# A change to a kernel

A Trainium2 kernel in raw Bass. Each change is traced through the code before it is run; then its result is given, and at the end why.

## The inputs

From the reference program:

~~~python
D_MODEL = 1024
BATCH = 1
SEQ = 256
DEPTH = 2
HEAD_DIM = 64
A_GROUPS = 4
A_GROUP_CH = 128
A_WIDTH = A_GROUPS * A_GROUP_CH
CHUNK = 128
DILATED_PATTERNS = ((128, 1), (512, 4), (2048, 16))
B_HEADS_PER_GROUP = 4
B_HEADS = len(DILATED_PATTERNS) * B_HEADS_PER_GROUP
B_WIDTH = B_HEADS * HEAD_DIM
B_OUT = B_HEADS_PER_GROUP * HEAD_DIM
BLOCK = 128
ROPE_THETA = 500000.0
ROPE_DIMS = HEAD_DIM // 4
C_HEADS = 8
C_WIDTH = C_HEADS * HEAD_DIM
W_LORA = 64
A_LORA = 64
V_LORA = 32
G_LORA = 128
RWKV_GN_EPS = HEAD_DIM * 1e-5
IN_SPLIT_WIDTHS = (A_WIDTH, A_WIDTH, B_WIDTH, B_WIDTH, B_WIDTH, C_WIDTH, C_WIDTH, C_WIDTH)
IN_COLS = 2 * A_WIDTH + 3 * B_WIDTH + 3 * C_WIDTH
N_BRANCHES = 3
N_GROUPS = 4
EXPERTS_PER_GROUP = 4
N_EXPERTS = N_GROUPS * EXPERTS_PER_GROUP
EXPERT_FF = 512
TOP_K_IN_GROUP = 2
RMS_EPS = 1e-6
LN_EPS = 1e-5
kernel_name = 'hybrid_gated_mixers_hier_moe'
~~~

The reference program's inputs, by name, type and shape:

~~~text
x: float32 [1, 256, 1024]
positions: int32 [1, 256]
norm_mix_g: float32 [2, 1024]
w_in: float32 [2, 1024, 4864]
gmlp_ln_g: float32 [2, 512]
gmlp_ln_b: float32 [2, 512]
gmlp_ws: float32 [2, 4, 128, 128]
gmlp_bs: float32 [2, 4, 128]
rwkv_mu_rkv: float32 [2, 3, 512]
rwkv_mu_wag: float32 [2, 3, 1024]
rwkv_w0: float32 [2, 512]
rwkv_w1: float32 [2, 1024, 64]
rwkv_w2: float32 [2, 64, 512]
rwkv_a0: float32 [2, 512]
rwkv_a1: float32 [2, 1024, 64]
rwkv_a2: float32 [2, 64, 512]
rwkv_g1: float32 [2, 1024, 128]
rwkv_g2: float32 [2, 128, 512]
rwkv_k_k: float32 [2, 512]
rwkv_k_a: float32 [2, 512]
rwkv_r_k: float32 [2, 8, 64]
rwkv_ln_w: float32 [2, 512]
rwkv_ln_b: float32 [2, 512]
rwkv_mu_v: float32 [1, 1024]
rwkv_v0: float32 [1, 512]
rwkv_v1: float32 [1, 1024, 32]
rwkv_v2: float32 [1, 32, 512]
w_branch_a: float32 [2, 512, 1024]
w_branch_b: float32 [2, 256, 1024]
w_branch_c: float32 [2, 512, 1024]
w_gate: float32 [2, 1024, 3072]
b_gate: float32 [2, 3072]
w_out: float32 [2, 1024, 1024]
norm_ffn_g: float32 [2, 1024]
router_group_w: float32 [2, 1024, 4]
router_group_b: float32 [2, 4]
router_expert_w: float32 [2, 1024, 16]
router_expert_b: float32 [2, 16]
expert_w_gate: float32 [2, 16, 1024, 512]
expert_w_up: float32 [2, 16, 1024, 512]
expert_w_down: float32 [2, 16, 512, 1024]
final_norm_g: float32 [1024]
~~~

## The kernel

This version passes the check below. Parts that the changes do not touch are left out, as marked.

~~~python
from contextlib import ExitStack
import numpy as np
import concourse.bass as bass
from concourse import mybir
F32 = mybir.dt.float32
F32R = mybir.dt.float32r
I32 = mybir.dt.int32
ACT = mybir.ActivationFunctionType
ALU = mybir.AluOpType
AX_X = mybir.AxisListType.X
P = 128
S = 256
NT = S // P
D = 1024
KC = D // P
W = 512
# ... lines 17 to 23 left out
NG = 4
EPG = 4
# ... lines 26 to 34 left out
def constants():
# ... lines 36 to 56 left out
    rows = []
# ... lines 58 to 89 left out
SEGMENTS = [(0, 0), (1, 0), (0, 1), (2, 0), (1, 1), (0, 2), (2, 1), (1, 2), (0, 3), (2, 2), (1, 3), (2, 3)]
# ... lines 91 to 115 left out
def lo_counts(q):
    return (q + 2) // 3, q - (q + 2) // 3
CHUNK_BLOCKS = (len(REST) - 3, len(REST) - 2)
# ... lines 119 to 128 stand in the diff
        landed = [0] * (2 * RING)
        pieces = lo_p = lo_v = raw = 0
        n = 0
        freed = [None] * RING
        for layer in range(LAYERS):
            rows, blocks, branches, first = [], [], [], pieces
            for kind, arg, np_ in LOADS:
# ... lines 136 to 153 left out
                rows.append(row)
            self.loads.append(rows)
# ... lines 156 to 158 left out
            self.experts.append(dict(slots=slots, landed=list(landed), pieces=pieces, lo_p=lo_p, lo_v=lo_v,
                                     first=first))
            for k in range(2 * RING):
                landed[k] += 16 * 4 * (NG + 1)
            pieces += EXPERT_PIECES * (NG + 1)
            self.piece_at += [None] * (EXPERT_PIECES * (NG + 1))
            lo_p += lo_counts(EXPERT_PIECES)[0] * (NG + 1)
            lo_v += lo_counts(EXPERT_PIECES)[1] * (NG + 1)
            freed = [[("lo_p", lo_p), ("lo_v", lo_v)]] * RING
PLAN = Plan()
# ... lines 169 to 173 left out
def hybrid_moe_kernel(nc, a):
    ctx = ExitStack()
    with ctx:
        def sb(name, shape, dt=F32):
            return ctx.enter_context(nc.sbuf_tensor(name, shape, dt))
        def sem(name):
            return ctx.enter_context(nc.semaphore(name))
        x = sb("x_res", [P, NT, D])
        hTh = sb("hTh", [P, KC, S], F32R)
        hTl = sb("hTl", [P, KC, S], F32R)
        ring = sb("ring", [P, RING, LOAD])
        wh = sb("wh", [P, HL, PIECE], F32R)
        wl = sb("wl", [P, HL, PIECE], F32R)
        proj = sb("proj", [P, NT, PCOLS])
        tab = sb("tab", [P, TABLE.shape[1]])
# ... lines 189 to 199 stand in the diff
        tmp2 = sb("tmp2", [P, W])
        tmp = [lw[:, 0, :], lw[:, 1, :], tmp2[:]]
        bc = sb("bc", [P, 6, W])
# ... lines 203 to 208 left out
        rw = sb("rw", [P, KC, 20])
# ... lines 210 to 214 left out
        PS = ctx.enter_context(nc.psum_tensor("PS", [P, 8, W], F32))
# ... lines 216 to 219 left out
        def view(at, *shape, of=arena):
            n = int(np.prod(shape))
            v = of[:, at:at + n]
            if len(shape) == 1:
                return v
            names = "abcd"[:len(shape)]
            return v.rearrange(f"p ({' '.join(names)}) -> p {' '.join(names)}",
                               **{k: s for k, s in zip(names[1:], shape[1:])})
        h_nat = view(0, NT, D)
        dhT = view(0, KC, S)
        mix = [view(2048, KC, S), view(4096, KC, S)]
        loraT = [view(6144 + 256 * m, S) for m in range(4)]
        hT = view(7168, KC, S)
        v_gate = view(2048, NT, W)
        v_old = view(0, NT, W)
        exps = [[view(4096 + 1536 * t + W * i, W) for i in range(3)] for t in range(NT)]
        SCb, SCk = view(0, CH, 2, P), view(2048, CH, 2, P)
        X, XT = view(4096, CH, P), view(5120, CH, P)
        Yl = view(6144, CH, P)
        bT, kT_c = view(6144, 4, P), view(6656, 4, P)
        Nl = [view(7168, CH, P), view(8192, CH, P)]
        qT, kT = view(0, 6, S), view(1536, 6, S)
        prob = [view(3072, 768), view(3840, 768)]
        probT = [view(4608, 6, P), view(5376, 6, P)]
        ws = view(6144, AG, P)
        wsT = view(6656, AG, P)
        yb = view(7168, NT, 256)
        vn = view(7680, W)
        yT_hi = [view(0, 4, S, of=arena_r), view(1024, 2, S, of=arena_r), view(1536, 4, S, of=arena_r)]
        yT_lo = [view(4608, 4, S, of=arena_r), view(7680, 2, S, of=arena_r), view(5632, 4, S, of=arena_r)]
        merged = view(2560, NT, D)
        gate = [proj[:, :, R0:R0 + W], proj[:, :, CK0:CK0 + W], proj[:, :, CV0:CV0 + W], aa, gg, view(6656, NT, W)]
        hT_router = view(2048, KC, S)
        hid = [view(2048, W), view(2560, W)]
# ... lines 254 to 259 stand in the diff
        def side_of(v, k, side):
            return v.rearrange("p (a b r) -> p a b r", b=2, r=2 ** k)[:, :, side, :]
        def side_of_heads(v, k, side):
            return v.rearrange("p h (a b r) -> p h a b r", b=2, r=2 ** k)[:, :, :, side, :]
        at_experts = []
        def raw_piece(ex, q):
            r = raw_slot(ring, proj, ex["slots"][q // 2 % (2 * RING)])
# ... lines 267 to 282 left out
        weight = small[:, 80:84]
        place = small[:, 84:86]
        inside = small[:, 86:96].rearrange("p (t b) -> p t b", t=NT)
# ... lines 286 to 290 left out
        bank_full = [sem(f"bank_full{b}") for b in range(8)]
        bank_read = [sem(f"bank_read{b}") for b in range(8)]
# ... lines 293 to 303 left out
        pick_ready = sem("pick_ready")
        own_ready = sem("own_ready")
# ... lines 306 to 311 stand in the diff
        hidTh_ready = sem("hidTh_ready")
        mTh_ready = sem("mTh_ready")
# ... lines 314 to 332 left out
        hnat_ready = sem("hnat_ready")
        hT_v = sem("hT_v")
        hT_a = sem("hT_a")
# ... lines 336 to 386 left out
        def _(sp):
            sp.dma_start(x[:], a["x"].rearrange("b (t p) d -> p (b t) d", p=P)).then_inc(x_in, 16)
            sp.dma_start(tab[:, 0:FIRST_COLS], a["table"][:, 0:FIRST_COLS]).then_inc(const_in, 16)
            def rows(layer):
                if layer == 0:
                    sp.wait_ge(rows_clear, 1)
                for r0, n, src in ((0, 8, a["norm_mix_g"][layer].rearrange("(r p) -> r p", p=P)),
                                   (8, 24, a["rwkv_mu_wag"][layer].rearrange("m (r p) -> (m r) p", p=P)),
                                   (32, 8, a["rwkv_mu_v"][0].rearrange("(r p) -> r p", p=P)),
                                   (40, 8, a["norm_ffn_g"][layer].rearrange("(r p) -> r p", p=P)),
                                   (48, 4, a["gmlp_bs"][layer])):
                    sp.dma_start(vec_rows[r0:r0 + n, :], src).then_inc(rows_in, 16)
                for r0, n, src in ((0, 6, a["b_gate"][layer].rearrange("(r n) -> r n", n=W)),
                                   (6, 1, a["rwkv_w0"][layer:layer + 1]),
                                   (7, 1, a["rwkv_a0"][layer:layer + 1]),
                                   (8, 1, a["rwkv_v0"][0:1])):
                    sp.dma_start(bias_rows[r0:r0 + n, :], src).then_inc(rows_in, 16)
                sp.dma_start(bias_rows[9:10, 0:4], a["router_group_b"][layer:layer + 1]).then_inc(rows_in, 16)
                sp.dma_start(bias_rows[9:10, 4:20], a["router_expert_b"][layer:layer + 1]).then_inc(rows_in, 16)
# ... lines 406 to 414 left out
            def load(layer, row):
                kind, arg, slot = row["kind"], row["arg"], row["slot"]
                for name, value in row["wait"] or ():
                    sp.wait_ge(stream[name], value)
# ... lines 419 to 443 left out
            def expert_loads(layer, i, group, first):
                ex = PLAN.experts[layer]
                n_p, n_v = lo_counts(EXPERT_PIECES)
                start = group * (EPG * D * W)
                for m in range(EXPERT_LOADS):
                    k = m % (2 * RING)
                    which, e = SEGMENTS[m // 2]
# ... lines 451 to 468 left out
                    sp.dma_start(dst, src.rearrange("(c p n) -> p c n", p=P, n=n)).then_inc(landed[ex["slots"][k]], 16)
            rows(0)
            for layer in range(LAYERS):
# ... lines 472 to 494 left out
                ex = PLAN.experts[layer]
                sp.wait_ge(lo_p, ex["lo_p"])
# ... lines 497 to 510 left out
                largest, which = counts(sp)
# ... lines 512 to 523 left out
        def _(pool):
            def lo(layer, p):
                slot, _, i = PLAN.piece_at[p]
                pool.wait_ge(hi_ready, p + 1)
                pool.tensor_tensor(wl[:, p % HL, :], ring[:, slot, i * PIECE:(i + 1) * PIECE],
                                   wh[:, p % HL, :].bitcast(F32), ALU.subtract).then_inc(lo_p, 1)
            def expert_lo(layer, i):
                ex = PLAN.experts[layer]
                for q in range(EXPERT_PIECES):
                    if q % 3 == 0:
                        k = (ex["pieces"] + q) % HL
                        pool.wait_ge(hi_ready, i * EXPERT_PIECES + (ex["pieces"] + q + 1))
                        pool.tensor_tensor(pieces_of(wl[:, k, :], q), raw_piece(ex, q),
                                           pieces_of(wh[:, k, :].bitcast(F32), q), ALU.subtract).then_inc(lo_p, 1)
            for layer in range(LAYERS):
                blocks = PLAN.blocks[layer]
# ... lines 540 to 544 left out
                for c in range(NT):
# ... lines 546 to 550 left out
                    for k in range(LEVELS):
# ... lines 552 to 556 left out
                        m = tab[:, at:at + P].unsqueeze(1).to_broadcast([P, CH, P])
                        pool.tensor_tensor(Nl[k % 2], SCb[:, :, 0, :], m, ALU.mult).then_inc(n_ready, 1)
                    for p in range(p1 + 2, p1 + 4):
# ... lines 560 to 565 stand in the diff
                largest, _ = counts(pool)
                with pool.If(largest > P):
                    expert_lo(layer, NG)
# ... lines 569 to 572 left out
        def _(pe):
            jobs, fulls = [0] * 8, [0] * 8
            raw = [0]
            def open_bank(b):
                if jobs[b]:
                    pe.wait_ge(bank_read[b], jobs[b])
            def close_bank(b, mm):
                mm.then_inc(bank_full[b], 1)
                jobs[b] += 1
                fulls[b] += 1
            def raw_load(layer, n):
                row = PLAN.loads[layer][n]
                pe.wait_ge(landed[row["slot"]], row["landed"])
                return ring[:, row["slot"], :]
            def transposes(bank, srcs):
                open_bank(bank)
                for i, s in enumerate(srcs):
                    n = s.shape[0]
                    mm = pe.transpose(PS[:, bank, i * P:i * P + n], s, ident[0:n, 0:n])
                close_bank(bank, mm)
            def norm_transposes(n, kind):
                for i, bank in enumerate((2, 4, 3, 5)):
                    if i % 2 == 0:
                        pe.wait_ge(hnat_ready, 2 * (n - 1) + i // 2 + 1)
                        if kind == "mix":
                            pe.wait_ge(hnat_a, n + i // 2)
                    transposes(bank, [h_nat[:, t, (2 * i + j) * P:(2 * i + j + 1) * P] for j in range(2)
                                      for t in range(NT)])
            def add_bias(out, row, n):
                return pe.matmul(out, selector[:, row:row + 1].to_broadcast([64, P]), bias_parts[:, 0:n],
                                 start=False, stop=True)
            def dense_piece(layer, blk, j, banks=(0, 1), bias=None, tiles=range(NT), branch=None):
# ... lines 605 to 612 left out
                ex = PLAN.experts[layer]
                pe.wait_ge(lo_p, ex["lo_p"] - (ex["pieces"] - 1 - p))
# ... lines 615 to 641 left out
            def raw_done(n=1):
                pe.drain().then_inc(raw_used, n)
            pe.wait_ge(const_in, 16)
            for layer in range(LAYERS):
# ... lines 646 to 705 left out
                for c in range(NT):
# ... lines 707 to 713 left out
                    for half in range(2):
                        for b, lhs, i in ((4, bT, 0), (5, bT, 1), (6, kT_c, 0), (7, kT_c, 1)):
                            rows = slice(64 * i, 64 * i + 64)
# ... lines 717 to 803 left out
                def attend_scores(job):
                    head, t = job // NT, job % NT
                    n = (t + 1) * P
                    for gr in range(3):
                        hh = gr * BHG + head
                        rows, q = slice(64 * (hh % 2), 64 * (hh % 2) + 64), hh // 2
# ... lines 810 to 862 left out
                for br in range(3):
                    if br:
                        dense(layer, gates[br + 3], bias=br + 3)
                    for half in range(2):
                        _, p0, p1 = PLAN.branches[layer][2 * br + half]
# ... lines 868 to 873 left out
                pe.wait_ge(bank_read[2], jobs[2])
                pe.wait_ge(bank_read[3], jobs[3])
# ... lines 876 to 878 left out
                pe.wait_ge(hT_v, 3 * layer + 3)
                pe.wait_ge(hT_a, 2 * layer + 2)
                for t in range(NT):
                    b = 6 + t
                    open_bank(b)
                    for c in range(KC):
# ... lines 885 to 888 left out
                    close_bank(b, add_bias(PS[:, b, 0:20], 9, 20))
                pe.wait_ge(g_ready, layer + 1)
                open_bank(4)
                pe.matmul(PS[:, 4, 0:4], const("low_strict"), hot[:, 0, :], start=True, stop=True)
                pe.matmul(PS[:, 4, 4:8], const("ones"), hot[:, 0, :], start=True, stop=False)
                pe.matmul(PS[:, 4, 4:8], const("low_strict"), hot[:, 1, :], start=False, stop=True)
# ... lines 895 to 904 stand in the diff
                    for t in range(NT):
                        mm = pe.matmul(PS[:, b, 0:EPG], pick01[:, t, :], own[:, t, :],
# ... lines 907 to 918 stand in the diff
                def signal(ins, s):
                    ins.then_inc(s, 1)
                    tally[s.name] = (s, tally.get(s.name, (s, 0))[1] + 1)
                def group_tile(i, more):
                    def wait_bank(b, n):
                        pe.wait_ge(bank_read[b], i * TILE_JOBS[b] + (base[b] + n))
                    def turn_hidden(e):
                        pe.wait_ge(bank_read[4], i * TILE_JOBS[4] + (base[4] + e + 1))
                        wait_bank(1, e)
                        for c in range(4):
# ... lines 929 to 953 stand in the diff
                            q = 4 * s + r
                            n_p, n_v = lo_counts(q + 1)
                            if q % 3 == 0:
                                pe.wait_ge(lo_p, i * lo_counts(EXPERT_PIECES)[0] + (ex["lo_p"] + n_p))
                            else:
                                pe.wait_ge(lo_v, i * lo_counts(EXPERT_PIECES)[1] + (ex["lo_v"] + n_v))
                            k = (ex["pieces"] + q) % HL
                            h_ = wh[:, k, :].rearrange("p (c n) -> p c n", c=2)
                            l_ = wl[:, k, :].rearrange("p (c n) -> p c n", c=2)
                            if which < 2:
                                b, n = ((0, e), (4, e))[which]
# ... lines 965 to 970 left out
                            for j in range(2):
                                if which < 2:
                                    xh, xl = xTh[:, 2 * r + j, :], xTl[:, 2 * r + j, :]
# ... lines 974 to 981 left out
                            signal(mm, piece_used)
                            if which == 0 and r == 1 and e:
                                turn_hidden(e - 1)
                    for half in range(2):
# ... lines 986 to 992 stand in the diff
                    group_tile(i, True)
                largest, _ = counts(pe)
                tally.clear()
                with pe.If(largest > P):
                    group_tile(NG, False)
# ... lines 998 to 1001 left out
                for b in range(8):
                    jobs[b] += NG * TILE_JOBS[b] + LAST_JOBS[b]
                    fulls[b] += NG * TILE_FULL[b] + LAST_FULL[b]
        @block.scalar
        def _(act):
# ... lines 1007 to 1009 left out
            def take(b):
                taken[b] += 1
                act.wait_ge(bank_full[b], taken[b])
            def give(b):
                act.sem_inc(bank_read[b], 1)
            def step(ins):
                steps[0] += 1
                ins.then_inc(a_step, 1)
                act.wait_ge(a_step, steps[0])
            def evac(b, out, func=ACT.Copy, signal=None, n=W, rows=P, scale=1.0, pat=None, piece=None):
                if piece is None:
                    take(b)
                else:
                    act.wait_ge(piece_used, piece)
                src = PS[0:rows, b, 0:n]
                step(act.activation(out, src if pat is None else src.rearrange(*pat[0], **pat[1]), func, scale=scale))
                give(b)
                if signal is not None:
                    act.sem_inc(signal, 1)
            def norm(n, kind):
# ... lines 1030 to 1050 left out
                for i, b in enumerate((2, 3)):
# ... lines 1052 to 1060 left out
                    if i:
                        act.sem_inc(hT_a, 1)
                    if kind == "mix":
# ... lines 1064 to 1067 left out
                        act.wait_ge(hT_v, 3 * layer + i + 1)
                        act.activation(hTh[:, 4 * i + 2:4 * i + 4, :], hT[:, 4 * i + 2:4 * i + 4, :], ACT.Copy)\
                            .then_inc(hTh_ready, 1)
            def hi_upto(layer, p1):
                for p in range(done[0], min(p1, PLAN.blocks[layer][-1][2])):
                    slot, value, i = PLAN.piece_at[p]
                    act.wait_ge(landed[slot], value)
# ... lines 1075 to 1087 left out
            for layer in range(LAYERS):
# ... lines 1089 to 1096 left out
                act.activation(bias_parts[0:32, :], bias_rows[:], ACT.Copy).then_inc(bias_hi, 1)
# ... lines 1098 to 1192 left out
                for dst, n in zip(yT_hi, (4, 2, 4)):
                    for q in range(n // 2):
                        b = 2 + q % 2
                        take(b)
                        act.activation(dst[:, 2 * q:2 * q + 2, :], PS[:, b, :].rearrange("p (c t) -> p c t", c=2),
                                       ACT.Copy).then_inc(yTh_ready, 1)
# ... lines 1199 to 1204 left out
                for q in range(4):
                    b = 2 + q % 2
                    take(b)
                    act.activation(hTh[:, 2 * q:2 * q + 2, :], PS[:, b, :].rearrange("p (c t) -> p c t", c=2),
# ... lines 1209 to 1225 stand in the diff
                    tally[s.name] = (s, tally.get(s.name, (s, 0))[1] + 1)
                def group_tile(i, more):
                    def full(b, n):
                        act.wait_ge(bank_full[b], i * TILE_FULL[b] + (base_full[b] + n + 1))
                    def through(q):
                        act.wait_ge(piece_used, i * EXPERT_PIECES + (PLAN.experts[layer]["pieces"] + q + 1))
                    def hi(q):
                        m = q // 2
                        k = m % (2 * RING)
                        slot = ex["slots"][k]
                        if q % 2 == 0:
                            act.wait_ge(landed[slot], i * 64 + (ex["landed"][slot] + 16 * (m // (2 * RING) + 1)))
                        act.wait_ge(piece_used, i * EXPERT_PIECES + (ex["pieces"] + q - HL + 1))
                        w = (ex["pieces"] + q) % HL
                        signal(act.activation(pieces_of(wh[:, w, :], q), raw_piece(ex, q), ACT.Copy), hi_ready)
                    def turned_hi(e):
# ... lines 1242 to 1247 stand in the diff
                        ahead = range(4 * s + 4, 4 * s + 8) if s < 11 else ()
                        for q in ahead[0:2]:
                            hi(q)
                        if which == 0 and e:
# ... lines 1252 to 1254 left out
                        if which == 0:
                            through(4 * s + 3)
                            signal(act.activation(hid[e % 2], PS[:, 0, :], ACT.Silu), bank_read[0])
# ... lines 1258 to 1268 stand in the diff
                               bank_read[2 + half])
                with act.Fori(0, NG) as i:
# ... lines 1271 to 1273 left out
                with act.If(largest > P):
                    group_tile(NG, False)
# ... lines 1276 to 1279 left out
                for b in range(8):
                    taken[b] = base_full[b] + NG * TILE_FULL[b] + LAST_FULL[b]
            norm(2 * LAYERS + 1, "final")
        @block.vector
        def _(dve):
            taken = [0] * 8
            steps = [0]
            def take(b):
                taken[b] += 1
                dve.wait_ge(bank_full[b], taken[b])
            def give(b):
                dve.sem_inc(bank_read[b], 1)
            def step(ins):
                steps[0] += 1
                ins.then_inc(v_step, 1)
                dve.wait_ge(v_step, steps[0])
# ... lines 1296 to 1308 left out
            def norm(n, kind):
# ... lines 1310 to 1319 left out
                for half in range(2):
# ... lines 1321 to 1327 left out
                    if kind != "final":
                        dve.sem_inc(hnat_ready, 1)
# ... lines 1330 to 1337 left out
                for i, b in enumerate((4, 5)):
# ... lines 1339 to 1347 left out
                    if kind == "mix":
                        dve.sem_inc(hT_v, 1)
# ... lines 1350 to 1354 left out
                if kind == "router":
                    dve.sem_inc(hT_v, 1)
# ... lines 1357 to 1375 left out
            for layer in range(LAYERS):
                norm(2 * layer + 1, "mix")
                dve.wait_ge(hT_a, 2 * layer + 1)
# ... lines 1379 to 1382 left out
                dve.tensor_tensor(bias_parts[32:64, :], bias_rows[:], bias_parts[0:32, :].bitcast(F32),
                                  ALU.subtract).then_inc(bias_lo, 1)
# ... lines 1385 to 1594 left out
                for br in range(3):
                    for half in range(2):
                        for t in range(NT):
# ... lines 1598 to 1600 left out
                            if t == NT - 1:
                                dve.wait_ge(piece_used, PLAN.branches[layer][2 * br + half][2])
# ... lines 1603 to 1610 left out
                for q in range(4):
# ... lines 1612 to 1615 left out
                    dve.sem_inc(bank_read[b], 1)
                for half, blk in enumerate(BLOCK_ORDER["out"]):
                    for t in range(NT):
                        if t == NT - 1:
                            dve.wait_ge(piece_used, PLAN.blocks[layer][blk][2])
# ... lines 1621 to 1632 left out
                ex = rt[:, 40:50].rearrange("p (t n) -> p t n", t=NT)
# ... lines 1634 to 1638 left out
                prod = rt[:, 96:128].rearrange("p (t g n) -> p t g n", t=NT, g=NG)
# ... lines 1640 to 1643 left out
                place3, over3 = place.unsqueeze(2), over.unsqueeze(2)
                plan_f = rt[:, 152:154]
                fb = const("first").unsqueeze(1).to_broadcast([P, NT, 4])
                def choose(hot_, vals, top):
                    step(dve.tensor_reduce(top, vals, AX_X, ALU.max))
                    tt(hot_, vals, top.to_broadcast([P, NT, 4]), ALU.is_equal)
                    tt(hot_, hot_, fb, ALU.mult)
                    step(dve.tensor_reduce(mx, hot_, AX_X, ALU.max))
                    tt(hot_, hot_, mx.to_broadcast([P, NT, 4]), ALU.is_equal)
                choose(one[0], lg[:, :, 0:4], mg)
                dve.sem_inc(g_ready, 1)
                tt(ex[:, :, 0:4], lg[:, :, 0:4], mg.to_broadcast([P, NT, 4]), ALU.subtract)
                take(4)
                step(dve.tensor_copy(rt[:, 132:144], PS[:, 4, 0:12]))
                give(4)
                tt(ranks, ranks, hot, ALU.mult)
                step(dve.tensor_reduce(place3, ranks, AX_X, ALU.add))
                ts(over, place, float(P), None, ALU.is_ge)
                stt(place, over, -float(P), place, ALU.mult, ALU.add)
                step(dve.tensor_copy(inside[:, :, NG:NG + 1], over3))
                ts(over, over, -1.0, 1.0, ALU.mult, ALU.add)
                tt(inside[:, :, 0:NG], hot, over3.to_broadcast([P, NT, NG]), ALU.mult)
                spot = const("place")
                def pick_tile(b):
                    for t in range(NT):
# ... lines 1669 to 1676 stand in the diff
                step(dve.tensor_reduce(plan_f[:, 1:2], big, AX_X, ALU.max))
                step(dve.tensor_copy(plan_i[:], plan_f))
                dve.sem_inc(plan_ready, 1)
                for t in range(NT):
                    tt(prod[:, t], lg[:, t, 4:20].rearrange("p (g n) -> p g n", g=NG),
                       one[0][:, t, :].unsqueeze(2).to_broadcast([P, NG, 4]), ALU.mult)
# ... lines 1683 to 1687 left out
                tt(ex[:, :, 4:5], m12[1], m12[0], ALU.subtract)
                dve.sem_inc(logit_ready, 1)
                dve.wait_ge(rexp_ready, layer + 1)
                step(dve.tensor_reduce(gpr, ex[:, :, 0:4], AX_X, ALU.add))
                ts(den2, ex[:, :, 4:5], 1.0, None, ALU.add)
                tt(gpr, gpr, den2, ALU.mult)
                step(dve.reciprocal(gpr, gpr))
                tt(one[2], one[2], ex[:, :, 4:5].to_broadcast([P, NT, 4]), ALU.mult)
                tt(one[1], one[1], one[2], ALU.add)
                tt(own, one[1], gpr.to_broadcast([P, NT, 4]), ALU.mult)
# ... lines 1698 to 1713 stand in the diff
                    tally[s.name] = (s, tally.get(s.name, (s, 0))[1] + 1)
                def group_tile(i, more):
                    def full(b, n):
                        dve.wait_ge(bank_full[b], i * TILE_FULL[b] + (base_full[b] + n + 1))
                    def through(q):
                        dve.wait_ge(piece_used, i * EXPERT_PIECES + (PLAN.experts[layer]["pieces"] + q + 1))
                    def lo(q):
# ... lines 1721 to 1724 left out
                        signal(dve.tensor_tensor(pieces_of(wl[:, w, :], q), raw_piece(exp_, q),
                                                 pieces_of(wh[:, w, :].bitcast(F32), q), ALU.subtract), lo_v)
                    def turned_lo(e):
# ... lines 1728 to 1740 stand in the diff
                            lo(q)
                        if which == 0 and e:
                            turned_lo(e - 1)
                        for q in ahead[2:3]:
                            lo(q)
                        if which == 1:
# ... lines 1747 to 1768 stand in the diff
                    group_tile(i, True)
                dve.wait_ge(bank_read[4], base[4] + NG * TILE_JOBS[4])
                dve.sem_inc(tiles_done, 1)
                largest, _ = counts(dve)
                tally.clear()
                with dve.If(largest > P):
                    group_tile(NG, False)
# ... lines 1776 to 1778 left out
                for b in range(8):
                    taken[b] = base_full[b] + NG * TILE_FULL[b] + LAST_FULL[b]
                dve.wait_ge(bank_read[4], base[4] + NG * TILE_JOBS[4] + LAST_JOBS[4])
# ... lines 1782 to 1784 left out
            for t in range(NT):
                if t:
                    dve.wait_ge(hnat_a, 2 * LAYERS + 2)
                tt(h_nat[:, t, :], h_nat[:, t, :], fg, ALU.mult)
# ... lines 1789 to 1811 left out
~~~

## The check

Each version is built for the chip and then run in the instruction-level simulator with its race detector on. The run must end, and the outputs must be finite and agree with the reference within bounds. A version can fail by a data race, a semaphore race, a deadlock, NaN or inf, wrong values, a read of memory that it has not written, or a refusal by the build. The simulator fills memory that was never written with NaN and refuses most reads of bytes that still belong to an earlier tile.

## Change 1, to the kernel above

~~~diff
--- before.py
+++ after.py
@@ -119,10 +119,10 @@
 REST_QKV = 2 * (len(REST) - 2)
 BLOCK_ORDER = {"time": range(0, 3), "rest": range(3, 3 + len(REST)), "gate": range(3 + len(REST), 9 + len(REST)),
                "out": range(9 + len(REST), 11 + len(REST))}
-TILE_FULL = {0: 0, 1: 4, 2: 0, 3: 0, 4: 1, 5: 2, 6: 2, 7: 3}
-LAST_FULL = {0: 0, 1: 4, 2: 0, 3: 0, 4: 1, 5: 1, 6: 1, 7: 2}
-TILE_JOBS = {0: 4, 1: 4, 2: 1, 3: 1, 4: 5, 5: 2, 6: 2, 7: 3}
-LAST_JOBS = {0: 4, 1: 4, 2: 1, 3: 1, 4: 5, 5: 1, 6: 1, 7: 2}
+TILE_FULL = {0: 0, 1: 4, 2: 0, 3: 0, 4: 1, 5: 1, 6: 1, 7: 3}
+LAST_FULL = {0: 0, 1: 4, 2: 0, 3: 0, 4: 1, 5: 3, 6: 3, 7: 3}
+TILE_JOBS = {0: 4, 1: 4, 2: 1, 3: 1, 4: 5, 5: 1, 6: 1, 7: 3}
+LAST_JOBS = {0: 4, 1: 4, 2: 1, 3: 1, 4: 5, 5: 3, 6: 3, 7: 3}
 class Plan:
     def __init__(self):
         self.loads, self.blocks, self.branches, self.experts, self.piece_at = [], [], [], [], []
@@ -189,11 +189,14 @@
         at_arena = (nc.sbuf_base + 31) // 32 * 32
         arena = sb("arena", [P, 9216])
         arena_r = nc.alloc_sbuf_tensor_at("arena_r", [P, 9216], F32R, offset=at_arena)
+        at_lw = (nc.sbuf_base + 31) // 32 * 32
         lw = sb("lw", [P, NT, W])
         aa = sb("aa", [P, NT, W])
         gg = sb("gg", [P, NT, W])
         kk = sb("kk", [P, NT, W])
         at_krT = (nc.sbuf_base + 31) // 32 * 32
+        assert at_krT == at_lw + 4 * 4 * NT * W
+        mix_r = nc.alloc_sbuf_tensor_at("mix_r", [P, 4 * NT * W], F32R, offset=at_lw)
         krT = sb("krT", [P, 4, 2, P])
         hidTh = nc.alloc_sbuf_tensor_at("hidTh", [P, 4, P], F32R, offset=at_krT)
         hidTl = nc.alloc_sbuf_tensor_at("hidTl", [P, 4, P], F32R, offset=at_krT + 4 * W)
@@ -254,6 +257,11 @@
         pickT = view(3072, NT, P)
         pick01 = view(3328, NT, P)
         group_sum = view(3584, NT, W)
+        h_hi = [hTh[:, 4:8, :].rearrange("p a n -> p (a n)"), hTl[:, 4:8, :].rearrange("p a n -> p (a n)")]
+        h_lo = view(0, NT, D, of=arena_r)
+        later_hi = view(4608, NG, KC, P, of=arena_r)
+        pick_all = view(7680, NT, NG * P, of=arena_r)
+        later_lo = mix_r[:].rearrange("p (s c n) -> p s c n", s=NG, c=KC)
         xTh = hTh[:, 0:4, :].rearrange("p a (b n) -> p (a b) n", b=2)
         xTl = hTl[:, 0:4, :].rearrange("p a (b n) -> p (a b) n", b=2)
         HALF_COLS = P // 2
@@ -306,6 +314,9 @@
         x_ready = sem("x_ready")
         rn_ready = sem("rn_ready")
         hnat_a = sem("hnat_a")
+        hh_ready = sem("hh_ready")
+        hl_ready = sem("hl_ready")
+        xTl_ready = sem("xTl_ready")
         xTh_ready = sem("xTh_ready")
         g_ready = sem("g_ready")
         exps_ready = sem("exps_ready")
@@ -560,6 +571,12 @@
                         lo(layer, p)
                 for p in range(p1 + 4, blocks[-1][2]):
                     lo(layer, p)
+                pool.wait_ge(hT_a, 2 * layer + 2)
+                pool.wait_ge(hT_v, 3 * layer + 3)
+                for t in range(NT):
+                    pool.wait_ge(hh_ready, NT * layer + t + 1)
+                    pool.tensor_tensor(h_lo[:, t, :], h_nat[:, t, :], h_hi[t].bitcast(F32), ALU.subtract)\
+                        .then_inc(hl_ready, 1)
                 with pool.Fori(0, NG) as i:
                     expert_lo(layer, i)
                 pool.wait_ge(plan_ready, layer + 1)
@@ -895,10 +912,10 @@
                 pe.matmul(PS[:, 4, 8:12], const("ones"), hot[:, 0, :], start=True, stop=False)
                 close_bank(4, pe.matmul(PS[:, 4, 8:12], const("ones"), hot[:, 1, :], start=False, stop=True))
                 ex = PLAN.experts[layer]
-                def gather(b, part):
-                    for c in range(4 * part, 4 * part + 4):
+                def gather_last(b, rows):
+                    for c in range(4 * (b - 5), 4 * (b - 5) + 4):
                         for t in range(NT):
-                            mm = pe.matmul(PS[:, b, (c % 4) * P:(c % 4 + 1) * P], h_nat[:, t, c * P:(c + 1) * P],
+                            mm = pe.matmul(PS[:, b, (c % 4) * P:(c % 4 + 1) * P], rows(t)[:, c * P:(c + 1) * P],
                                            pick01[:, t, :], start=(t == 0), stop=(t == NT - 1))
                     return mm
                 def gather_weights(b):
@@ -907,12 +924,14 @@
                                        start=(t == 0), stop=(t == NT - 1))
                     return mm
                 pe.wait_ge(pick_ready, layer * (NG + 1) + 1)
-                for b in (5, 6):
-                    open_bank(b)
-                    close_bank(b, gather(b, b - 5))
-                pe.wait_ge(own_ready, layer + 1)
-                open_bank(7)
-                close_bank(7, gather_weights(7))
+                pe.wait_ge(hl_ready, NT * (layer + 1))
+                for c in range(KC):
+                    for b, rows in ((c % 4, lambda t: h_hi[t]), (4 + c % 4, lambda t: h_lo[:, t, :])):
+                        open_bank(b)
+                        for t in range(NT):
+                            mm = pe.matmul(PS[:, b, :], rows(t)[:, c * P:(c + 1) * P], pick_all[:, t, :],
+                                           start=(t == 0), stop=(t == NT - 1))
+                        close_bank(b, mm)
                 base = list(jobs)
                 at_experts.append((base, list(fulls)))
                 tally = {}
@@ -929,25 +948,26 @@
                             mm = pe.transpose(PS[:, 1, c * P:(c + 1) * P], hid[e % 2][:, c * P:(c + 1) * P], ident)
                         signal(mm, bank_full[1])
                     pe.wait_ge(pick_ready, i + (layer * (NG + 1) + 1))
+                    if not more:
+                        for n, rows in enumerate((lambda t: h_hi[t].bitcast(F32), lambda t: h_nat[:, t, :])):
+                            for b in (5, 6):
+                                wait_bank(b, n)
+                                signal(gather_last(b, rows), bank_full[b])
                     wait_bank(7, 0)
                     for t in range(NT):
                         mm = pe.transpose(PS[:, 7, t * P:(t + 1) * P], pick01[:, t, :], ident)
                     signal(mm, bank_full[7])
                     for s, (which, e) in enumerate(SEGMENTS):
                         if which == 0 and e == 0:
-                            wait_bank(5, 0)
-                            wait_bank(6, 0)
+                            x_count = i + (layer * (NG + 2) + (1 if more else 2))
+                            pe.wait_ge(xTh_ready, x_count)
+                            pe.wait_ge(xTl_ready, x_count)
+                        if which == 1 and e == 0:
+                            pe.wait_ge(own_ready, layer + 1)
+                            wait_bank(7, 1)
+                            signal(gather_weights(7), bank_full[7])
                         if s == 11:
-                            if more:
-                                pe.wait_ge(pick_ready, i + (layer * (NG + 1) + 2))
-                                wait_bank(5, 0)
-                                signal(gather(5, 0), bank_full[5])
                             turn_hidden(3)
-                            if more:
-                                wait_bank(6, 0)
-                                signal(gather(6, 1), bank_full[6])
-                                wait_bank(7, 1)
-                                signal(gather_weights(7), bank_full[7])
                         if which == 2:
                             pe.wait_ge(bank_read[1], i * TILE_JOBS[1] + (base[1] + e + 1))
                         for r in range(4):
@@ -986,7 +1006,7 @@
                         pe.wait_ge(bank_read[2 + half], i * TILE_JOBS[2] + (base[2 + half] + 1))
                     for n, b in enumerate((7, 5, 6, 4)):
                         t, half = n // 2, n % 2
-                        wait_bank(b, {7: 2, 5: 1, 6: 1, 4: 4}[b] if more else {7: 1, 5: 0, 6: 0, 4: 4}[b])
+                        wait_bank(b, {7: 2, 5: 0 if more else 2, 6: 0 if more else 2, 4: 4}[b])
                         signal(pe.matmul(PS[:, b, :], pickT[:, t, :], group_sum[:, half, :], start=True, stop=True),
                                bank_full[b])
                 with pe.Fori(0, NG) as i:
@@ -1209,17 +1229,23 @@
                                    ACT.Copy).then_inc(mTh_ready, 1)
                 hi_upto(layer, blocks[-1][2])
                 norm(2 * layer + 2, "router")
+                for t in range(NT):
+                    act.wait_ge(hnat_ready, 4 * layer + 4)
+                    act.activation(h_hi[t], h_nat[:, t, :], ACT.Copy).then_inc(hh_ready, 1)
                 act.wait_ge(logit_ready, layer + 1)
                 step(act.activation(rt[:, 40:50], rt[:, 40:50], ACT.Exp))
                 act.sem_inc(rexp_ready, 1)
                 ex = PLAN.experts[layer]
                 base, base_full = at_experts[layer]
-                def gathered_hi(b, value):
-                    act.wait_ge(bank_full[b], value)
-                    return act.activation(xTh[:, 4 * (b - 5):4 * (b - 5) + 4, :],
-                                          PS[:, b, :].rearrange("p (c t) -> p c t", c=4), ACT.Copy)
-                for b in (5, 6):
-                    gathered_hi(b, base_full[b]).then_inc(xTh_ready, 1)
+                for c in range(KC):
+                    b = c % 4
+                    take(b)
+                    act.activation(xTh[:, c, :], PS[:, b, 0:P], ACT.Copy)
+                    act.activation(later_hi[:, 0:NG - 1, c, :], PS[:, b, P:NG * P].rearrange("p (s n) -> p s n", n=P),
+                                   ACT.Copy).then_inc(bank_read[b], 1)
+                for b in (2, 3):
+                    act.wait_ge(bank_read[b], base[b])
+                act.sem_inc(xTh_ready, 1)
                 tally = {}
                 def signal(ins, s):
                     ins.then_inc(s, 1)
@@ -1242,6 +1268,14 @@
                         full(1, e)
                         signal(act.activation(hidTh[:], PS[:, 1, :].rearrange("p (c t) -> p c t", c=4), ACT.Copy),
                                hidTh_ready)
+                    if not more:
+                        for b in (5, 6):
+                            full(b, 0)
+                            signal(act.activation(xTh[:, 4 * (b - 5):4 * (b - 5) + 4, :],
+                                                  PS[:, b, :].rearrange("p (c t) -> p c t", c=4), ACT.Copy),
+                                   bank_read[b])
+                        act.wait_ge(bank_read[6], i * TILE_JOBS[6] + (base[6] + 1))
+                        signal(act.drain(), xTh_ready)
                     for q in range(4):
                         hi(q)
                     for s, (which, e) in enumerate(SEGMENTS):
@@ -1258,11 +1292,12 @@
                         for q in ahead[3:4]:
                             hi(q)
                         if s == 10:
-                            if more:
-                                signal(gathered_hi(5, i * TILE_FULL[5] + (base_full[5] + 1)), xTh_ready)
                             turned_hi(3)
                             if more:
-                                signal(gathered_hi(6, i * TILE_FULL[6] + (base_full[6] + 1)), xTh_ready)
+                                through(4 * s + 3)
+                                signal(act.activation(xTh.rearrange("p c n -> p (c n)"),
+                                                      later_hi[:, bass.ds(i, 1), :, :].rearrange("p s c n -> p (s c n)"),
+                                                      ACT.Copy), xTh_ready)
                     for half in range(2):
                         through(EXPERT_PIECES - 2 + half)
                         signal(act.activation(group_sum[:, half, :], PS[:, 2 + half, :], ACT.Copy),
@@ -1669,8 +1704,22 @@
                         ins = dve.tensor_scalar(pick01[:, t, :], spot, place[:, t:t + 1], inside[:, t, bass.ds(b, 1)],
                                                 ALU.is_equal, ALU.mult)
                     return ins
+                for t in range(NT):
+                    step(dve.scalar_tensor_tensor(
+                        out=pick_all[:, t, :].rearrange("p (s n) -> p s n", n=P),
+                        in0=spot.unsqueeze(1).to_broadcast([P, NG, P]), scalar=place[:, t:t + 1],
+                        in1=inside[:, t, 0:NG].unsqueeze(2).to_broadcast([P, NG, P]),
+                        op0=ALU.is_equal, op1=ALU.mult))
                 step(pick_tile(0))
                 dve.sem_inc(pick_ready, 1)
+                for c in range(KC):
+                    b = 4 + c % 4
+                    take(b)
+                    dve.tensor_copy(xTl[:, c, :], PS[:, b, 0:P])
+                    step(dve.tensor_copy(later_lo[:, 0:NG - 1, c, :],
+                                         PS[:, b, P:NG * P].rearrange("p (s n) -> p s n", n=P)))
+                    give(b)
+                dve.sem_inc(xTl_ready, 1)
                 step(dve.tensor_reduce(plan_f[:, 0:1], total, AX_X, ALU.max))
                 ts(big, total, float(P), None, ALU.is_gt)
                 tt(big, big, const("index"), ALU.mult)
@@ -1698,16 +1747,6 @@
                 dve.sem_inc(own_ready, 1)
                 exp_ = PLAN.experts[layer]
                 base, base_full = at_experts[layer]
-                def gathered_lo(b, value):
-                    dve.wait_ge(xTh_ready, value)
-                    c = 4 * (b - 5)
-                    return dve.tensor_tensor(xTl[:, c:c + 4, :], PS[:, b, :].rearrange("p (c t) -> p c t", c=4),
-                                             xTh[:, c:c + 4, :].bitcast(F32), ALU.subtract)
-                x0 = layer * 2 * (NG + 1)
-                for b in (5, 6):
-                    gathered_lo(b, x0 + b - 4).then_inc(bank_read[b], 1)
-                dve.wait_ge(bank_full[7], base_full[7])
-                dve.tensor_copy(weight, PS[:, 7, 0:EPG]).then_inc(bank_read[7], 1)
                 tally = {}
                 def signal(ins, s):
                     ins.then_inc(s, 1)
@@ -1728,13 +1767,18 @@
                         dve.wait_ge(hidTh_ready, i * EPG + (layer * EPG * (NG + 1) + e + 1))
                         signal(dve.tensor_tensor(hidTl[:], PS[:, 1, :].rearrange("p (c t) -> p c t", c=4),
                                                  hidTh[:].bitcast(F32), ALU.subtract), bank_read[1])
+                    if not more:
+                        for b in (5, 6):
+                            full(b, 1)
+                            signal(dve.tensor_copy(xTl[:, 4 * (b - 5):4 * (b - 5) + 4, :],
+                                                   PS[:, b, :].rearrange("p (c t) -> p c t", c=4)), bank_read[b])
+                        dve.wait_ge(bank_read[6], i * TILE_JOBS[6] + (base[6] + 2))
+                        signal(dve.drain(), xTl_ready)
                     for q in range(4):
                         lo(q)
                     full(7, 0)
                     signal(dve.tensor_copy(pickT, PS[:, 7, 0:NT * P].rearrange("p (t n) -> p t n", t=NT)),
                            bank_read[7])
-                    if more:
-                        signal(pick_tile(i + 1), pick_ready)
                     for s, (which, e) in enumerate(SEGMENTS):
                         ahead = range(4 * s + 4, 4 * s + 8) if s < 11 else ()
                         for q in ahead[0:2]:
@@ -1747,22 +1791,24 @@
                             through(4 * s + 3)
                             dve.wait_ge(bank_read[0], i * TILE_JOBS[0] + (base[0] + e + 1))
                             if e == 0:
-                                dve.wait_ge(bank_read[7], i * TILE_JOBS[7] + base[7])
+                                full(7, 1)
+                                signal(dve.tensor_copy(weight, PS[:, 7, 0:EPG]), bank_read[7])
+                                dve.wait_ge(bank_read[7], i * TILE_JOBS[7] + (base[7] + 2))
+                                if more:
+                                    signal(pick_tile(i + 1), pick_ready)
                             signal(dve.scalar_tensor_tensor(out=hid[e % 2], in0=PS[:, 4, :], scalar=weight[:, e:e + 1],
                                                             in1=hid[e % 2], op0=ALU.mult, op1=ALU.mult), bank_read[4])
                         for q in ahead[3:4]:
                             lo(q)
                         if s == 10:
-                            if more:
-                                signal(gathered_lo(5, i * 2 + (x0 + 3)), bank_read[5])
                             turned_lo(3)
                             if more:
-                                signal(gathered_lo(6, i * 2 + (x0 + 4)), bank_read[6])
-                                full(7, 1)
-                                signal(dve.tensor_copy(weight, PS[:, 7, 0:EPG]), bank_read[7])
+                                signal(dve.tensor_copy(
+                                    xTl.rearrange("p c n -> p (c n)"),
+                                    later_lo[:, bass.ds(i, 1), :, :].rearrange("p s c n -> p (s c n)")), xTl_ready)
                     for n, b in enumerate((7, 5, 6, 4)):
                         t, half = n // 2, n % 2
-                        full(b, {7: 2, 5: 1, 6: 1, 4: 0}[b] if more else {7: 1, 5: 0, 6: 0, 4: 0}[b])
+                        full(b, {7: 2, 5: 0 if more else 2, 6: 0 if more else 2, 4: 0}[b])
                         xs = x[:, t, half * W:(half + 1) * W]
                         signal(dve.tensor_tensor(xs, xs, PS[:, b, :], ALU.add), bank_read[b])
                 with dve.Fori(0, NG) as i:
~~~

### Trace

1. The diff, in order.
   - `TILE_FULL`, `LAST_FULL`, `TILE_JOBS`, `LAST_JOBS`: counts for banks 5, 6, 7.
   - `mix_r`: F32R alias over `lw`, `aa`, `gg`, `kk`, with an assert.
   - Views `h_hi` (upper halves of `hTh`, `hTl`), `h_lo` (arena 0), `later_hi` (4608), `pick_all` (7680), `later_lo` (`mix_r`).
   - Semaphores `hh_ready`, `hl_ready`, `xTl_ready`.
   - Pool: writes `h_lo` before `expert_lo`.
   - PE: up-front gather of all four groups into banks 0-7, eight chunks; `gather_last` for the overflow tile; weights gather moved to bank 7 inside the tile.
   - ACT: writes `h_hi`; drains banks 0-3 into `xTh` and `later_hi`; copies the next slot at s == 10.
   - DVE: writes `pick_all`; drains banks 4-7 into `xTl` and `later_lo`; `weight` and `pick_tile(i + 1)` move; old `gathered_lo` goes.

2. Counts per normal tile. Bank 5 and bank 6 carry one scatter matmul each: full 1, jobs 1. Bank 7 carries the pick transpose, the weights and a scatter: 3 and 3. The last tile adds two gathers on 5 and 6: 3 and 3. The scatter waits `{7: 2, 5: 0 if more else 2, ...}` match. The tables agree with the code.

3. Does the alias fit? Four tensors of NT*W = 1024 floats take 16384 bytes, and the assert asks for 4*4*2*512 = 16384. `later_lo` needs 4*8*128 = 4096 floats, exactly `mix_r`. `h_hi[t]` holds 4*256 = 1024 floats, one row of D. These close.

4. Do `later_hi` and `pick_all` collide? `later_hi` spans 4608 to 8704, and `pick_all` 7680 to 8704. Only slots 0 to 2 are written, ending at 4608 + 3*1024 = 7680. At i = 3 the copies read slot 3, which holds `pick_all` on one side and `kk` on the other. Both are initialised by then in this program's flow, but the `kk` bytes through `kk` and not through `mix_r`, and the overflow tile replaces `xTh` and `xTl` before use. No bytes of a live slot are overwritten.

5. Is `h_nat` still needed when Pool replaces it in place? `h_lo` and `h_nat` share arena 0 to 2048. Pool waits `hT_a` at 2*layer + 2 and `hT_v` at 3*layer + 3, so banks 2, 3, 4, 5 of the router transposes have been consumed, and then `hh_ready`, so ACT has read that row. For t = 0, ACT may still read row 1, which is disjoint. `gather_last` later reads `h_nat` as the low part, and that is what the bytes then hold. Ordered.

6. May ACT write `h_hi` over `hTh` and `hTl`? It waits `hnat_ready` at 4*layer + 4: two increments per norm, norm number 2*layer + 2. DVE reaches that norm only after `piece_used` for the out blocks, so PE has finished reading the old operands. Closed.

7. The new gather operands: `h_hi` slices are F32R [128, 128], and `pick_all[:, t, :]` is F32R [128, 512]. The output is 512 fp32, one 2 KiB bank, the limit in the Trainium skill's page on PSUM. Gathers open with `start` at t = 0 and nothing shares the bank. Legal.

8. Now the up-front gather's progress. PE's loop is
   `for b, rows in ((c % 4, ...), (4 + c % 4, ...)): open_bank(b) ... close_bank(b, mm)`.
   Let J be `jobs[0]` before it.
   - c = 0: banks 0 and 4. Afterwards `jobs[0]` = J + 1.
   - c = 1, 2, 3: banks 1 and 5, 2 and 6, 3 and 7.
   - c = 4: `open_bank(0)` waits `bank_read[0]` >= J + 1, before any matmul to bank 4.
   Who gives that increment? Only ACT's chunk loop, `act.activation(later_hi[...]...).then_inc(bank_read[b], 1)` with b = c % 4 = 0. DVE's loop serves 4 + c % 4 only.

9. Has ACT reached that loop? Its order is: `h_hi` copies, `act.wait_ge(logit_ready, layer + 1)`, the Exp step, `act.sem_inc(rexp_ready, 1)`, then `for c in range(KC)`. So at layer 0 it needs `logit_ready` >= 1 before it drains anything.

10. Where does DVE increment `logit_ready`? After `pick_ready`, DVE enters its own new loop: c = 0 to 7, `take(b)` on b = 4 + c % 4. Only after all eight comes `dve.sem_inc(xTl_ready, 1)`, then the `plan_f` reductions, `plan_ready`, the `prod` work, and `dve.sem_inc(logit_ready, 1)`. Could an earlier increment meet the wait? The value rises once per layer at that place, and ACT's Exp reads `rt[:, 40:50]`, whose entry 4 is computed in the line directly before it. No earlier increment is printed.

11. Running the three queues at layer 0:
   - DVE takes c = 0, 1, 2, 3 from banks 4, 5, 6, 7 and gives them back.
   - DVE at c = 4 calls `take(4)`, waiting for a second gather in bank 4.
   - PE at c = 4 must first pass `open_bank(0)`, waiting for ACT's read of bank 0.
   - ACT sits at `wait_ge(logit_ready, 1)`, which DVE posts only after c = 7.
   The chain is DVE on PE, PE on ACT, ACT on DVE. Could instructions slip past? The waits are issued on each engine's own stream in program order, and the Trainium skill's PSUM page gives ScalarE and VectorE strict FIFO queues and has matmuls start and complete in program order. The cycle is closed.

12. In the old text, was this cycle absent? PE gathered into banks 5 and 6 once each with no reuse, and DVE reached `logit_ready` without waiting for any gathered bank. The new bank reuse at c = 4 together with the DVE drain placed before the logits creates it. Pool and SP offer no release: Pool is in `expert_lo` waiting for `hi_ready`, and ACT issues no expert `hi` yet.

13. Remaining places, briefly. Inside the tile, `xTh` is rewritten at s == 10 after `through(4 * s + 3)`; segment 10 is (1, 3), the last consumer of x, so ACT's write is ordered. DVE's `xTl` copy at s == 10 follows its own `through` in the `which == 1` branch. `x_count` rises by NG + 2 per layer: one up-front, four in the loop, one in the overflow tile. Whether the untaken branch compensates the tally stands in left-out lines, and nothing printed contradicts it. `take` counters before the gather also depend on left-out lines.

14. Weighing. Build-side checks of shapes, alias and counts close. The cycle of step 11 is met in layer 0 on every schedule, irrespective of data, before the expert tiles begin. The forecast is a deadlock with PE at chunk 4's `open_bank(0)`, DVE at `take(4)` and ACT at `logit_ready`.

Verdict before the run: it deadlocks (chance of passing: 3 in 100).

### Result

The version deadlocked.

~~~text
DeadlockException: Deadlock detected!
simulate(): machine quiescent with 41 timeline(s) still parked — deadlock:
  core 0 I-12229: parked on SemWait { wait: SyncWait { sync_type: semaphore, id: 104, ant_name: Some("bank_full4"), wait_mode: sem_ge_imm, wait_value: Some(48), wait_reg: None }, receive_overhead_ns: 7 }
  core 0 I-1509: parked on SemWait { wait: SyncWait { sync_type: semaphore, id: 122, ant_name: Some("hi_ready"), wait_mode: sem_ge_reg, wait_value: None, wait_reg: Some("Pool_tmp_1506") }, receive_overhead_ns: 35 }
  core 0 I-197: parked on SemWait { wait: SyncWait { sync_type: semaphore, id: 123, ant_name: Some("lo_p"), wait_mode: sem_ge_imm, wait_value: Some(81), wait_reg: None }, receive_overhead_ns: 0 }
  core 0 I-4144: parked on SemWait { wait: SyncWait { sync_type: semaphore, id: 108, ant_name: Some("bank_read0"), wait_mode: sem_ge_imm, wait_value: Some(18), wait_reg: None }, receive_overhead_ns: 29 }
[cut]
~~~

## Why change 1 failed

Another version passed the same check. Against the failing version (the hunks that bear on the fault; 3 others are left out):

~~~diff
--- before.py
+++ after.py
@@ -1232,9 +1232,6 @@
                 for t in range(NT):
                     act.wait_ge(hnat_ready, 4 * layer + 4)
                     act.activation(h_hi[t], h_nat[:, t, :], ACT.Copy).then_inc(hh_ready, 1)
-                act.wait_ge(logit_ready, layer + 1)
-                step(act.activation(rt[:, 40:50], rt[:, 40:50], ACT.Exp))
-                act.sem_inc(rexp_ready, 1)
                 ex = PLAN.experts[layer]
                 base, base_full = at_experts[layer]
                 for c in range(KC):
@@ -1246,6 +1243,9 @@
                 for b in (2, 3):
                     act.wait_ge(bank_read[b], base[b])
                 act.sem_inc(xTh_ready, 1)
+                act.wait_ge(logit_ready, layer + 1)
+                step(act.activation(rt[:, 40:50], rt[:, 40:50], ACT.Exp))
+                act.sem_inc(rexp_ready, 1)
                 tally = {}
                 def signal(ins, s):
                     ins.then_inc(s, 1)
~~~

The cause is a three-engine wait cycle. ACT waits `act.wait_ge(logit_ready, layer + 1)` before its loop `for c in range(KC)`, the only reader of the gathered banks 0 to 3. PE reuses those banks. At c = 4, `open_bank(0)` needs the `bank_read[0]` increment that ACT's loop gives for c = 0. DVE's new loop sits before `dve.sem_inc(logit_ready, 1)`, and at c = 4 its `take(4)` needs PE's second gather into bank 4, which PE issues only after bank 0 opens.

The message shows two of the three edges: `bank_full4` parked at 48 (likely DVE's `take(4)`) and `bank_read0` parked at 18 (likely PE's `open_bank(0)`). The `logit_ready` wait is not in the printed part. `hi_ready` on Pool and `lo_p` at 81 (likely SP) are likely followers, since ACT has not reached the expert `hi` copies.

The repair moves the `logit_ready` wait, the Exp and `rexp_ready` below the drain loop. ACT then frees banks 0 to 3 without DVE, so the cycle is cured. The three hunks left out are not printed, and the cycle opens without them.

The deciding rule comes from the code: each engine meets its waits in program order. The skill's hang page counts unsatisfiable semaphore waits among the causes of hangs, so a chip would hang too (not run).

The trace in hindsight. The forecast was right, with the right cause. Steps 8 to 11 decided it. Recounted: c = 4 is the first reuse of banks 0 and 4, because b = c % 4 and 4 + c % 4, and `bank_read0` at 18 is that wait if J is 17, a value that the printed lines do not give. Step 12's claim that Pool waits for `hi_ready` is confirmed by the message. Step 4's "Both are initialised by then" rested on left-out lines for `kk`. Step 13 rested on left-out lines for the untaken branch and the `take` counters. The failing run stops before the expert tiles, so it does not settle the untaken branch.

To carry over. When a gather is widened so that it reuses PSUM banks, list for each bank's second use which engine must drain the first, and what that engine waits for earlier in its stream. A drain placed behind a signal that another drain loop must precede closes a cycle when that loop itself needs a gather that the producer issues only after the first drain.
